# A change to a kernel

A Trainium2 kernel in raw Bass. Each change is traced through the code before it is run; then its result is given, and at the end why.

## The inputs

From the reference program:

~~~python
D_MODEL = 1024
BATCH = 1
SEQ = 2048
DEPTH = 1
N_MIXERS = 4
BLOCK = 128
EPS = 1e-6
SB_HEADS = 16
SB_HEAD_DIM = D_MODEL // SB_HEADS
SB_WIDTH = SB_HEADS * SB_HEAD_DIM
GM_WIDTH = 2 * D_MODEL
GM_CHUNK = 128
GM_GROUPS = 16
CV_WIDTH = 2 * D_MODEL
CV_KERNEL = 31
FX_HEADS = 16
FX_HEAD_DIM = D_MODEL // FX_HEADS
FX_WIDTH = FX_HEADS * FX_HEAD_DIM
kernel_name = "hybrid_sb_gmlp_conv_fox_trunk"
_drawn_inputs = setup_inputs
def setup_inputs(seed: int = 0) -> dict:
    key = jax.random.key(seed)
    ks = iter(jax.random.split(key, 32))
    nA, nB, nC, nD = _layer_counts()
    f32 = jnp.float32
    def nrm(shape, scale):
        return jax.random.normal(next(ks), shape, f32) * scale
    def gain(n, width):
        return 1.0 + nrm((n, width), 0.02)
    d_in = D_MODEL ** -0.5
    return {
        "x": nrm((BATCH, SEQ, D_MODEL), 1.0),
        "a_norm": gain(nA, D_MODEL),
        "a_w_in": nrm((nA, D_MODEL, 4 * SB_WIDTH), d_in),
        "a_w_out": nrm((nA, SB_WIDTH, D_MODEL), SB_WIDTH ** -0.5),
        "b_norm": gain(nB, D_MODEL),
        "b_w_in": nrm((nB, D_MODEL, 3 * GM_WIDTH), d_in),
        "b_v_ln_g": gain(nB, GM_WIDTH),
        "b_v_ln_b": nrm((nB, GM_WIDTH), 0.02),
        "b_w_s": nrm((nB, GM_GROUPS, GM_CHUNK, GM_CHUNK), GM_CHUNK ** -0.5),
        "b_b_s": 1.0 + nrm((nB, GM_GROUPS, GM_CHUNK), 0.1),
        "b_w_out": nrm((nB, GM_WIDTH, D_MODEL), GM_WIDTH ** -0.5),
        "c_norm": gain(nC, D_MODEL),
        "c_w_in": nrm((nC, D_MODEL, 3 * CV_WIDTH), d_in),
        "c_conv_w": nrm((nC, CV_KERNEL, CV_WIDTH), CV_KERNEL ** -0.5),
        "c_conv_b": nrm((nC, CV_WIDTH), 0.02),
        "c_ln_g": gain(nC, CV_WIDTH),
        "c_ln_b": nrm((nC, CV_WIDTH), 0.02),
        "c_w_out": nrm((nC, CV_WIDTH, D_MODEL), CV_WIDTH ** -0.5),
        "d_norm": gain(nD, D_MODEL),
        "d_w_in": nrm((nD, D_MODEL, 4 * FX_WIDTH + FX_HEADS), d_in),
        "d_b_f": 3.0 + nrm((nD, FX_HEADS), 0.5),
        "d_w_out": nrm((nD, FX_WIDTH, D_MODEL), FX_WIDTH ** -0.5),
        "final_norm": 1.0 + nrm((D_MODEL,), 0.02),
    }
def setup_inputs(seed=0):
    import zlib
    import numpy as np
    out = dict(_drawn_inputs(seed))
    spreads = {}
    factors = {'a_norm': 4.658, 'final_norm': 2.825}
    for name, (base, spread) in spreads.items():
        noise = np.random.default_rng([zlib.crc32(name.encode()), seed]).standard_normal(out[name].shape)
        drawn = base * np.exp(spread * noise) if base else spread * noise
        out[name] = __import__('jax').numpy.asarray(drawn.astype(out[name].dtype))
    for name, factor in factors.items():
        out[name] = (out[name] * factor).astype(out[name].dtype)
    return out
~~~

## The kernel

This version passes the check below. Parts that the changes do not touch are left out, as marked.

~~~python
import concourse.bass as bass
from concourse import mybir
from contextlib import ExitStack
F32 = mybir.dt.float32
F32R = mybir.dt.float32r
BF16 = mybir.dt.bfloat16
ALU = mybir.AluOpType
ACT = mybir.ActivationFunctionType
P = 128
S = 2048
D = 1024
H = 16
DH = D // H
KT = D // P
NB = S // P
CH = 512
NC = S // CH
CB = CH // P
EPS = 1e-6
Z_SCALE = DH ** -0.5
F32_BYTES = 4
TILE = KT * P * F32_BYTES
HEAD = S * F32_BYTES
TOP = 229344
AT_W_HI = TOP - TILE
AT_W_LO = TOP - 2 * TILE
AT_KL = AT_W_LO - 3 * HEAD // NC
AT_KH = AT_KL - HEAD
# ... lines 29 to 34 stand in the diff
    return ap.bitcast(F32)
def pass_waits(eng, passed):
    eng.sem_inc(passed, 1)
def rms_chain(nc, dve, chain, count, mean_sq, root, recip, tmp):
    def link(ins):
        nonlocal count
        ins.then_inc(chain, 1)
        count = count + 1
        dve.wait_ge(chain, count)
    link(nc.vector.reciprocal(recip, root))
    link(nc.vector.tensor_tensor(tmp, recip, recip, ALU.mult))
    link(nc.vector.tensor_tensor(tmp, tmp, mean_sq, ALU.mult))
    link(nc.vector.tensor_scalar(tmp, tmp, -0.5, 1.5, ALU.mult, ALU.add))
    link(nc.vector.tensor_tensor(recip, recip, tmp, ALU.mult))
    return count
CHAIN = 5
def phase_norm_and_v(nc, x, xT, a_norm, w_v, w_qkg, v_dram, hT_hi, hT_lo, ident, raw, xT_row, s_tile, s_vout, s_zout,
                     tile0_hi, tile0_lo):
    with ExitStack() as ctx:
        def sb(name, shape, dt):
            return ctx.enter_context(nc.sbuf_tensor(name, shape, dt))
        def pb(name):
            return ctx.enter_context(nc.psum_tensor(name, [P, CH], F32))
        def sem(name):
            return ctx.enter_context(nc.semaphore(name))
        w_hi = sb("wv_hi", [P, KT, CH], F32R)
        w_lo = sb("wv_lo", [P, KT, CH], F32R)
        xt = place(nc, "xt", [P, 2, D], F32, AT_W_LO)
        norm_col = sb("a_norm_col", [P, KT], F32)
        junk = sb("square_junk", [P, D], BF16)
        stg_hi = [sb(f"stage_hi{p}", [P, KT, P], F32R) for p in range(2)]
        stg_lo = [sb(f"stage_lo{p}", [P, KT, P], F32R) for p in range(2)]
        vst = sb("v_stage", [P, 2, CH], F32)
        stat = sb("stat", [P, 2, 4], F32)
        scale = sb("token_scale", [P, NB], F32)
        zeros = sb("zeros", [DH // 2, D // (DH // 2)], F32)
# ... lines 71 to 73 left out
        s_norm = sem("norm_col_loaded")
        s_x = [sem(f"x_loaded{p}") for p in range(2)]
# ... lines 76 to 80 left out
        s_sumsq = sem("sum_squares_ready")
        s_mean = sem("mean_square_ready")
        s_root = sem("root_ready")
# ... lines 84 to 97 left out
        quarter = [slice(2 * q, 2 * q + 2) for q in range(QW)]
        spot = [raw[:, 0, :], raw[:, 1, :], raw[:, 0, :], xt[:, 1, :], raw[:, 1, :], raw[:, 0, :], xt[:, 0, :], xt[:, 1, :]]
        w_raw = [place_n.rearrange("p (k n) -> p k n", k=2) for place_n in spot]
        with nc.Block() as block:
            @block.sync
            def _(sp):
# ... lines 104 to 106 left out
                def load_x(s, p, first=False):
                    if not first:
                        sp.wait_ge(s_sumsq, s - 1)
                    sp.dma_start(xt[:, p, :], x[bass.ds(s * P, P), :]).then_inc(s_x[p], 16)
# ... lines 111 to 115 left out
                sp.dma_start(norm_col[:], a_norm).then_inc(s_norm, 16)
# ... lines 117 to 135 left out
                for n in (6, 7):
                    sp.wait_ge(s_sumsq, NB - 7 + n)
# ... lines 138 to 144 left out
            def _(pool):
# ... lines 146 to 149 left out
                with pool.Fori(0, NB // 2) as i:
                    for p in range(2):
                        pool.wait_ge(s_lo, 2 * i + p + 1)
                        pass_waits(pool, s_passed)
                        nc.gpsimd.tensor_copy(hT_lo[:, :, bass.ts(2 * i + p, P)], as_f32(stg_lo[p][:])).then_inc(s_keep_lo, 1)
            @block.scalar
            def _(act):
                def squares(s, p, first=False):
                    act.wait_ge(s_x[p], 8 * (s - p) + 16)
                    if not first:
                        act.wait_ge(s_sumsq, s)
                    nc.scalar.activation(junk[:], xt[:, p, :], ACT.Square,
                                         accum_out=stat[:, p, 0:1]).then_inc(s_sumsq, 1)
                    act.wait_ge(s_mean, s + 1)
                    nc.scalar.activation(stat[:, p, 2:3], stat[:, p, 1:2], ACT.Sqrt).then_inc(s_root, 1)
# ... lines 165 to 171 left out
                def evacuate(s, p, block_of_s, half, first=False):
# ... lines 173 to 177 left out
                    nc.scalar.activation(vst[:, p, :], vp[p][:], ACT.Copy,
                                         scale=scale[:, bass.ds(block_of_s, 1)]).then_inc(s_vst, 1)
# ... lines 180 to 211 left out
                with act.Fori(0, NB // 2 - 1) as i:
# ... lines 213 to 220 left out
            def _(dve):
                def statistics(s, p):
                    dve.wait_ge(s_sumsq, s + 1)
                    nc.vector.tensor_scalar(stat[:, p, 1:2], stat[:, p, 0:1], 1.0 / D, EPS, ALU.mult, ALU.add).then_inc(s_mean, 1)
                    dve.wait_ge(s_root, s + 1)
                    rms_chain(nc, dve, s_chain, CHAIN * s, stat[:, p, 1:2], stat[:, p, 2:3], scale[:, bass.ds(s, 1)], stat[:, p, 3:4])
                def normed(s, p):
                    dve.wait_ge(s_xT[p], 8 * (s - p) + 16)
                    block = xT_row[:, p, :].rearrange("p (k t) -> p k t", k=KT)
                    nc.vector.tensor_tensor(block, block, norm_col[:].unsqueeze(2).to_broadcast([P, KT, P]),
                                            ALU.mult).then_inc(s_xn, 1)
                def stage_lo(s, p, first=False):
                    if not first:
# ... lines 234 to 237 left out
                def keep_hi(s, p):
                    nc.vector.tensor_copy(hT_hi[:, :, bass.ds(s * P, P)], as_f32(stg_hi[p][:])).then_inc(s_keep_hi, 1)
# ... lines 240 to 243 left out
                dve.wait_ge(s_norm, 16)
# ... lines 245 to 264 left out
                with dve.Fori(2, NB // 2 - 1) as i:
# ... lines 266 to 276 left out
                def reload(s, p, cols):
                    dve.wait_ge(s_v, s - 1)
                    nc.vector.tensor_copy(stg_hi[p][:], as_f32(hT_hi[:, :, cols]))
                    nc.vector.tensor_copy(stg_lo[p][:], as_f32(hT_lo[:, :, cols])).then_inc(s_stage, 1)
                dve.wait_ge(s_keep_hi, NB)
                dve.wait_ge(s_keep_lo, NB)
                reload(NB, 0, slice(0, P))
                for n in range(QW, 2 * QW):
# ... lines 285 to 294 stand in the diff
                nc.vector.tensor_tensor(tile0_lo[:], raw[:, 0, :].rearrange("p (k n) -> p k n", k=KT),
                                        as_f32(tile0_hi[:]), ALU.subtract)
            @block.tensor
            def _(pe):
                def products(p, ks):
                    for k in ks:
                        for n, (a, b) in enumerate(((stg_hi, w_hi), (stg_hi, w_lo), (stg_lo, w_hi))):
                            last = nc.tensor.matmul(vp[p][:], a[p][:, k, :], b[:, k, :],
                                                    start=(k == 0 and n == 0), stop=(k == KT - 1 and n == 2))
                    return last
                def project(s, p, staged, count, leaves=False, arrives=False):
                    pe.wait_ge(staged, count)
                    pe.wait_ge(s_vst, s - 1)
                    for q in range(QW):
                        if arrives:
                            pe.wait_ge(s_wlo, QW + q + 1)
                        last = products(p, range(2 * q, 2 * q + 2))
                        if leaves and q < QW - 1:
                            last.then_inc(s_wused, 1)
                    last.then_inc(s_v, 1)
                for q in range(QW):
                    pe.wait_ge(s_wlo, q + 1)
                    for p in range(2):
                        if q == 0:
                            pe.wait_ge(s_lo, p + 1)
                        last = products(p, range(2 * q, 2 * q + 2))
                        if q == QW - 1:
                            last.then_inc(s_v, 1)
                with pe.Fori(1, NB // 2 - 1) as i:
# ... lines 324 to 331 left out
                for b in range(NB):
                    turned = nc.tensor.transpose(sp_row[b // CB][:, (b % CB) * P:(b % CB + 1) * P],
                                                 scale[:, b:b + 1].to_broadcast([P, P]), ident[:])
                    if b % CB == CB - 1:
                        turned.then_inc(s_srow, 1)
                with pe.Fori(1, NB // 2) as i:
                    for p in range(2):
                        project(NB + 2 * i + p, p, s_stage, 2 * i + p + 1)
def phase_qkg(nc, w_qkg, v_dram, qk_hi, qk_lo, g_dram, dv_dram, hT_hi, hT_lo, raw, scale_row, s_wraw, s_vout,
              s_zout, tile0_hi, tile0_lo, head0, s_chunk, dv_head0, s_dv0, s_out):
    with ExitStack() as ctx:
        def sb(name, shape, dt):
            return ctx.enter_context(nc.sbuf_tensor(name, shape, dt))
        def sem(name):
            return ctx.enter_context(nc.semaphore(name))
        w_raw = raw[:].rearrange("p a (k n) -> p a k n", k=KT)
        w_hi = [tile0_hi, sb("w_hi1", [P, KT, P], F32R)]
        w_lo = [tile0_lo, sb("w_lo1", [P, KT, P], F32R)]
        out_hi = [sb(f"out_hi{h}", [P, NC // 2, CH], F32) for h in range(2)]
        out_lo = [sb(f"out_lo{h}", [P, NC // 2, CH], F32) for h in range(2)]
        va = place(nc, "v_here", [P, D], F32, AT_Q)
        vb = place(nc, "v_next", [P, D], F32, AT_Q + TILE)
        dv = place(nc, "dv_parts", [P, H, 2, DH], F32R, AT_KH)
        pp = [[ctx.enter_context(nc.psum_tensor(f"proj_ps{p}{c}", [P, CH], F32)) for c in range(NC)] for p in range(2)]
# ... lines 356 to 371 left out
        with nc.Block() as block:
            @block.sync
            def _(sp):
# ... lines 375 to 380 left out
                def load_dv(t):
                    sp.dma_start(va[:], v_dram[bass.ds(t * P, P), :]).then_inc(s_va, 16)
                    sp.dma_start(vb[:], v_dram[bass.ds(t * P + 1, P), :]).then_inc(s_va, 16)
# ... lines 384 to 388 left out
                def load(t, p, first=False):
                    if first:
                        sp.wait_ge(s_wlo1, 1)
                    else:
                        sp.wait_ge(s_wlo, t - 1)
                    sp.dma_start(w_raw[:, p, :, :], w_qkg[t + 2]).then_inc(s_wraw[p], 16)
# ... lines 395 to 397 left out
                def store(t):
                    rows = bass.ds(t * P, P)
                    for h in range(2):
                        cols = half_ready(t, h)
                        sp.dma_start(qk_hi[rows, cols], out_hi[h][:].rearrange("p c n -> p (c n)")).then_inc(s_out[h], 16)
                        sp.dma_start(qk_lo[rows, cols], out_lo[h][:].rearrange("p c n -> p (c n)")).then_inc(s_out[h], 16)
                def store_gate(t):
                    for h in range(2):
                        cols = half_ready(t, h)
                        sp.dma_start(g_dram[bass.ds((t - NQK) * P, P), cols],
                                     out_lo[h][:].rearrange("p c n -> p (c n)")).then_inc(s_out[h], 16)
# ... lines 409 to 428 left out
                for h in range(2):
                    sp.wait_ge(s_out[h], 32 * NQK)
# ... lines 431 to 433 left out
                sp.dma_start(as_f32(dv_head0[:]), dv_dram[0]).then_inc(s_dv0, 16)
# ... lines 435 to 455 left out
            def _(pe):
                def tile(t, p, first):
# ... lines 458 to 461 left out
                    for c in range(NC):
                        if not first:
                            pe.wait_ge(s_scaled, NC * (t - 2) + c + 1)
                        cols = slice(c * CH, (c + 1) * CH)
                        for k in range(KT):
                            for n, (a, b) in enumerate(((w_hi, hT_hi), (w_hi, hT_lo), (w_lo, hT_hi))):
                                last = nc.tensor.matmul(pp[p][c][:], a[p][:, k, :], b[:, k, cols],
                                                        start=(k == 0 and n == 0), stop=(k == KT - 1 and n == 2))
                        last.then_inc(s_pp, 1)
# ... lines 471 to 476 left out
            def _(act):
# ... lines 478 to 484 left out
                def dv_hi_of(t, first=False):
                    act.wait_ge(s_dif, t + 1)
                    if not first:
# ... lines 488 to 492 left out
                for p in range(2):
                    dv_hi_of(p, first=(p == 0))
                    tile_hi(p, ACT.Copy)
                with act.Fori(1, NQK // 2) as i:
# ... lines 497 to 499 left out
                with act.Fori(NQK // 2, NT // 2) as i:
# ... lines 501 to 503 left out
            def _(dve):
# ... lines 505 to 511 left out
                def tile_lo(t, p, op, stores):
# ... lines 513 to 516 left out
                    for c in range(NC):
                        h, n = c // (NC // 2), c % (NC // 2)
                        if stores is not None and n == 0:
                            dve.wait_ge(s_out[h], stores)
                        dve.wait_ge(s_pp, NC * t + c + 1)
                        nc.vector.tensor_tensor(out_lo[h][:, n, :], pp[p][c][:], scale_row[:, c * CH:(c + 1) * CH],
                                                ALU.mult).then_inc(s_scaled, 1)
# ... lines 524 to 530 left out
                with dve.Fori(1, NQK // 2) as i:
# ... lines 532 to 535 left out
                with dve.Fori(NQK // 2, NT // 2) as i:
                    for p in range(2):
                        tile_lo(2 * i + p, p, ALU.mult, 16 * (2 * i + p) + 16 * NQK)
def load_chunk(sp, head, qk_hi, qk_lo, j, loaded, with_hi=True, with_lo=True):
    q_t, kh_t, kl_t = head
    cols = slice(j * CH, (j + 1) * CH)
    for half in range(2):
        rows = slice(half * DH, (half + 1) * DH)
        if with_hi:
            sp.dma_start(as_f32(q_t[rows, cols]), (qk_hi, qk_lo)[half][0:DH, cols]).then_inc(loaded, 16)
            sp.dma_start(as_f32(kh_t[rows, cols]), qk_hi[D:D + DH, cols]).then_inc(loaded, 16)
        if with_lo:
            sp.dma_start(as_f32(kl_t[rows, cols]), qk_lo[D:D + DH, cols]).then_inc(loaded, 16)
def head_steps():
    return [(c, j, r) for c in range(NC) for j in range(c, NC) for r in range(CB)]
STEPS = head_steps()
HS = len(STEPS)
PAIR = 2 * HS
LEAD_SCORES = 8
LEAD_SCAN = 6
# ... lines 556 to 562 stand in the diff
        def pb(name):
            return ctx.enter_context(nc.psum_tensor(name, [P, CH], F32))
        def sem(name):
            return ctx.enter_context(nc.semaphore(name))
        q_t = [head0[0], sb("q_parts1", [P, S], F32R)]
        kh_t = [head0[1], sb("k_hi_twice1", [P, S], F32R)]
        kl_t = [head0[2], sb("k_lo_twice1", [P, S], F32R)]
        dv_t = [dv_head0, sb("dv_head1", [P, NB, P], F32R)]
        v_first = place(nc, "v_first_rows", [NB, D], F32, AT_SPARE)
        og_hi = place(nc, "first_o_hi", [P, KT, GT], F32, AT_KL)
        og_lo = place(nc, "first_o_lo", [P, KT, GT], F32, AT_DV)
        gate = place(nc, "first_gate", [P, KT, GT], F32, AT_SPARE)
        u_t = [[sb(f"u{n}_{r}", [P, CH], F32) for r in range(CB)] for n in range(RU)]
# ... lines 576 to 582 stand in the diff
        o_ps = [pb(f"o_ps{n}") for n in range(RO)]
        s_qk = [sem(f"qk_loaded{p}") for p in range(2)]
        s_const = sem("constants_ready")
        s_z = sem("scores_ready")
        s_u = sem("u_ready")
        s_r = sem("scan_ready")
        s_t = sem("turned")
        s_hi = sem("r_hi_ready")
# ... lines 591 to 597 left out
        s_gated = sem("first_group_steps")
# ... lines 599 to 609 left out
        def turn_width(m):
            c, j, r = STEPS[m % HS]
            return (sigma_block(m) + 1) * P if j == c else CH
        with nc.Block() as block:
            @block.sync
            def _(sp):
                def load(h, p):
                    rows = bass.ds(h * DH, DH)
                    krows = bass.ds(h * DH + D, DH)
                    for half in range(2):
                        part = slice(half * DH, (half + 1) * DH)
                        sp.dma_start(as_f32(q_t[p][part, :]), (qk_hi, qk_lo)[half][rows, :]).then_inc(s_qk[p], 16)
                        sp.dma_start(as_f32(kh_t[p][part, :]), qk_hi[krows, :]).then_inc(s_qk[p], 16)
                        sp.dma_start(as_f32(kl_t[p][part, :]), qk_lo[krows, :]).then_inc(s_qk[p], 16)
                def load_v(h, p):
                    sp.dma_start(as_f32(dv_t[p][:]), dv_dram[h]).then_inc(s_dv[p], 16)
                load_chunk(sp, head0, qk_hi, qk_lo, NC - 1, s_chunk[NC - 1], with_hi=False)
                for h in range(2):
                    sp.wait_ge(s_gout[h], 32 * 2 * KT + 16 * KT)
# ... lines 629 to 634 stand in the diff
                    pass_waits(sp, s_passed)
                    rows = bass.ds((2 * pairs + p) * DH, DH)
                    sp.dma_start(o_hi[rows, c * CH:(c + 1) * CH], o_st[c % RO][0:DH, :]).then_inc(s_oout[c % RO], 16)
                    sp.dma_start(o_lo[rows, c * CH:(c + 1) * CH], o_st[c % RO][DH:P, :]).then_inc(s_oout[c % RO], 16)
                with sp.Fori(0, H // 2 - 1) as i:
                    for p in range(2):
                        for c in range(NC):
                            store(i, NC * p + c)
                        load(2 * i + 2 + p, p)
                        load_v(2 * i + 2 + p, p)
                def load_group(part, rows):
                    k = slice(rows.start // P, rows.stop // P)
                    for tile, src in ((gate, g_dram), (og_hi, o_hi), (og_lo, o_lo)):
                        sp.dma_start(tile[:, k, :], src[rows, 0:GT].rearrange("(k p) t -> p k t", p=P)).then_inc(s_group[part], 16)
                for g in range(2 * NC):
                    store(H // 2 - 1, g)
                    if g == NC - 1:
                        for n in range(2):
                            sp.wait_ge(s_oout[n], 32 * (H - 1) * NC // 2)
                        load_group(0, slice(0, (KT - 1) * P))
                    if g == NC:
                        sp.wait_ge(s_oout[0], 32 * ((H - 1) * NC // 2 + 1))
                        load_group(1, slice((KT - 1) * P, D))
            @block.gpsimd
            def _(pool):
                nc.gpsimd.memset(unbroken[:], 1.0).then_inc(s_const, 1)
                pool.wait_ge(s_const, 1)
                nc.gpsimd.affine_select(out=unbroken[:], in_=unbroken[:], compare_op=ALU.is_ge, fill=0.0, base=0,
                                        pattern=[[-1, CH]], channel_multiplier=1).then_inc(s_const, 1)
                for k in range(KT):
                    if k:
                        pool.wait_ge(s_wolo, k)
                    pool.dma_start(wo_raw[:], w_out[k * P:(k + 1) * P, :]).then_inc(s_woraw, 16)
                    pool.wait_ge(s_woraw, 16 * (k + 1))
                    nc.gpsimd.tensor_copy(wo_hi[:, k, :], wo_raw[:]).then_inc(s_wohi, 1)
                    pool.wait_ge(s_wohi, k + 1)
                    nc.gpsimd.tensor_tensor(wo_lo[:, k, :], wo_raw[:], as_f32(wo_hi[:, k, :]), ALU.subtract).then_inc(s_wolo, 1)
                done = 0
                def link(ins):
                    nonlocal done
                    done += 1
                    ins.then_inc(s_gated, 1)
                    pool.wait_ge(s_gated, done)
                pool.wait_ge(s_vT, 1)
                for part, k in enumerate((slice(0, KT - 1), slice(KT - 1, KT))):
                    pool.wait_ge(s_group[part], 48)
                    link(nc.gpsimd.tensor_tensor(og_hi[:, k, :], og_hi[:, k, :], og_lo[:, k, :], ALU.add))
                    blocks = og_hi[:, k, :].rearrange("p k (b t) -> p k b t", t=P)
                    start_v = vT[:, k, 0:GB].unsqueeze(3).to_broadcast([P, k.stop - k.start, GB, P])
                    link(nc.gpsimd.tensor_tensor(blocks, blocks, start_v, ALU.add))
                    link(nc.gpsimd.tensor_tensor(og_hi[:, k, :], og_hi[:, k, :], gate[:, k, :], ALU.mult))
                    link(nc.gpsimd.tensor_copy(first_hi[:, k, :], og_hi[:, k, :]))
                    link(nc.gpsimd.tensor_tensor(first_lo[:, k, :], og_hi[:, k, :], as_f32(first_hi[:, k, :]), ALU.subtract))
            def over_pairs(eng, body):
                body(0, True, False)
                with eng.Fori(1, H // 2 - 1) as i:
# ... lines 691 to 693 left out
            def _(pe):
                def scores(at, m):
                    p, (c, j, r) = (m // HS) % 2, STEPS[m % HS]
                    lo = score_cols(m)
                    tau = slice(c * CH + r * P, c * CH + (r + 1) * P)
                    sig = slice(j * CH + lo, (j + 1) * CH)
                    out = z_ps[m % RZ][:, 0:CH - lo]
                    nc.tensor.matmul(out, q_t[p][:, tau], kh_t[p][:, sig], start=True, stop=False)
                    nc.tensor.matmul(out, q_t[p][:, tau], kl_t[p][:, sig], start=False, stop=True).then_inc(s_z, 1)
                def scores_waits(at, m, first):
                    p = (m // HS) % 2
                    if first and m < NC * CB:
                        if m % CB == 0:
                            pe.wait_ge(s_chunk[m // CB], NLOAD)
# ... lines 708 to 710 left out
                def turn(m):
# ... lines 712 to 714 left out
                    for t in range(turn_width(m) // P):
                        lo = t * P if j == c else 0
                        last = nc.tensor.transpose(t_ps[m % RT][:, t * P:(t + 1) * P],
                                                   u_t[unit][t][:, r * P - lo:(r + 1) * P - lo], ident[:])
                    last.then_inc(s_t, 1)
                def scans_for(m):
                    return m - m % CB + CB
                def weigh(m):
# ... lines 723 to 728 left out
                    last = nc.tensor.matmul(out[:, 0:w], weights, rt_lo[m % RT][:, 0:w], start=False, stop=end)
                    if end:
                        last.then_inc(s_o, 1)
                for m in range(LEAD_SCORES):
                    if m % CB == 0:
                        pe.wait_ge(s_chunk[m // CB], NLOAD)
# ... lines 735 to 741 left out
                for k in range(KT):
                    last = nc.tensor.transpose(o_ps[1][:, k * NB:(k + 1) * NB], v_first[:, k * P:(k + 1) * P], ident[0:NB, 0:NB])
                last.then_inc(s_vturned, 1)
                def pair(at, first, last):
                    for n in range(PAIR):
                        if n % HS == 0:
                            pe.wait_ge(s_dv[n // HS], 16 * (at // PAIR + 1))
                        if n + LEAD_SCORES < PAIR or not last:
                            scores_waits(at, n + LEAD_SCORES, first)
                            scores(at, n + LEAD_SCORES)
                        if n + LEAD_TURN < PAIR or not last:
# ... lines 753 to 758 left out
            def _(act):
                def stick(at, m):
                    w = CH - score_cols(m)
# ... lines 762 to 771 left out
                def empty(at, g, first):
                    c, pairs = g % NC, at // PAIR
                    act.wait_ge(s_o, NC * 2 * pairs + g + 1)
                    if not (first and g < RO):
                        act.wait_ge(s_oout[c % RO], 32 * (NC * pairs + g // RO))
# ... lines 777 to 783 left out
                nc.scalar.activation(vT[:].rearrange("p k b -> p (k b)"), o_ps[1][:, 0:KT * NB], ACT.Copy).then_inc(s_vT, 1)
                def pair(at, first, last):
                    for m in range(LEAD_TURN, PAIR + LEAD_TURN):
                        if m + LEAD_SCAN < PAIR or not last:
                            stick(at, m + LEAD_SCAN)
                        done = chunk_end(m - LEAD_TURN)
                        if done is not None:
                            empty(at, done, first)
                        if m < PAIR or not last:
# ... lines 793 to 795 left out
            def _(dve):
                def scan(at, m):
                    c, j, r = STEPS[m % HS]
                    u = u_t[(m // CB) % RU][r][:, 0:CH - score_cols(m)]
                    start, other, op = 1.0, unbroken[:, 0:CH - score_cols(m)], ALU.max
                    if j != c:
                        other, op = u, ALU.min
                        w = CH - score_cols(m - CB)
# ... lines 804 to 806 left out
                    nc.vector.tensor_tensor_scan(u, u, other, start, ALU.mult, op).then_inc(s_r, 1)
# ... lines 808 to 812 left out
                dve.wait_ge(s_const, 2)
                for m in range(LEAD_SCAN):
                    scan(0, m)
                def pair(at, first, last):
                    for m in range(PAIR):
                        if m + LEAD_SCAN < PAIR or not last:
                            scan(at, m + LEAD_SCAN)
                        lo(at, m)
# ... lines 821 to 827 stand in the diff
        def sem(name):
            return ctx.enter_context(nc.semaphore(name))
# ... lines 830 to 842 stand in the diff
        s_in = [sem(f"group_loaded{p}") for p in range(2)]
        s_x = [sem(f"x_again_loaded{b}") for b in range(GB)]
        s_sum = sem("o_sums")
        s_gated = sem("gated")
# ... lines 847 to 852 stand in the diff
        s_root = sem("y_root")
# ... lines 854 to 872 stand in the diff
                    sp.wait_ge(s_oout[n], 32 * H * NC // 2)
                load(2, 0)
                for b in range(GB):
                    load_x(1, b, False)
                def ahead(t, p):
                    sp.wait_ge(s_mlo, t - 2)
                    load(t, p)
                    for b in range(GB):
                        load_x(t - 1, b, False)
                with sp.Fori(1, NG // 2 - 1) as i:
                    ahead(2 * i + 1, 1)
                    ahead(2 * i + 2, 0)
                ahead(NG - 1, 1)
                for b in range(GB):
# ... lines 887 to 895 stand in the diff
                        if not first:
                            pe.wait_ge(s_res, GB * (t - 2) + b + 1)
                        tok = slice(b * P, (b + 1) * P)
                        for f in range(2):
                            cols = slice(f * CH, (f + 1) * CH)
                            for k in range(KT):
# ... lines 902 to 924 stand in the diff
                    n = GB * t + b
                    dve.wait_ge(s_y, n + 1)
                    dve.wait_ge(s_x[b], 16 * (t + 1))
                    for f in range(2):
# ... lines 929 to 942 stand in the diff
                    gate(2 * i + 2, 0)
                    for b in range(GB):
                        finish(2 * i + 1, 1, b)
# ... lines 946 to 953 stand in the diff
                    act.wait_ge(s_gated, t)
                    nc.scalar.activation(m_hi[p][:], oa[:, p], ACT.Copy).then_inc(s_mhi, 1)
                def finish(t, b, first=False):
                    n = GB * t + b
                    act.wait_ge(s_res, n + 1)
                    if not first:
                        act.wait_ge(s_sumsq, n)
                    nc.scalar.activation(junk[:], xt[:, b, :], ACT.Square, accum_out=stat[:, b, 0:1]).then_inc(s_sumsq, 1)
                    act.wait_ge(s_mean, n + 1)
                    nc.scalar.activation(stat[:, b, 2:3], stat[:, b, 1:2], ACT.Sqrt).then_inc(s_root, 1)
                    act.wait_ge(s_out, n + 1)
                    act.dma_start(out[bass.ds(t * GT + b * P, P), :], xt[:, b, :]).then_inc(s_stored[b], 16)
                hi(1, 1)
                for b in range(GB):
                    finish(0, b, first=(b == 0))
                with act.Fori(0, NG // 2 - 1) as i:
                    act.wait_ge(s_y, 2 * GB * i + GB)
                    hi(2 * i + 2, 0)
                    for b in range(GB):
                        finish(2 * i + 1, b)
# ... lines 974 to 981 stand in the diff
    v_dram = scratch("v_rows", [S + 1, D], F32)
    qk_hi = scratch("qk_hi_cols", [2 * D, S], F32)
    qk_lo = scratch("qk_lo_cols", [2 * D, S], F32)
    g_dram = scratch("gate_cols", [D, S], F32)
    dv_dram = scratch("dv_parts_dram", [H, P, NB, P], F32)
    o_hi = scratch("o_hi_cols", [D, S], F32)
    o_lo = scratch("o_lo_cols", [D, S], F32)
    with ExitStack() as ctx:
        def sem(name):
            return ctx.enter_context(nc.semaphore(name))
        ident = ctx.enter_context(nc.sbuf_tensor("ident", [P, P], F32))
        tile0_hi = place(nc, "w_hi0", [P, KT, P], F32R, AT_W_HI)
        tile0_lo = place(nc, "w_lo0", [P, KT, P], F32R, AT_W_LO)
        head0 = [place(nc, name, [P, S], F32R, offset)
                 for name, offset in (("q_parts0", AT_Q), ("k_hi_twice0", AT_KH), ("k_lo_twice0", AT_KL))]
# ... lines 997 to 1002 stand in the diff
        s_chunk = [sem(f"first_chunk_loaded{j}") for j in range(NC)]
        s_dv = [sem(f"dv_loaded{p}") for p in range(2)]
        s_gout = [sem(f"half_tile_stored{h}") for h in range(2)]
        s_oout = [sem(f"o_stored{n}") for n in range(RO)]
        with ExitStack() as projections:
            hT_hi = projections.enter_context(nc.sbuf_tensor("hT_hi", [P, KT, S], F32R))
            hT_lo = projections.enter_context(nc.sbuf_tensor("hT_lo", [P, KT, S], F32R))
            raw = projections.enter_context(nc.sbuf_tensor("w_raw", [P, 2, D], F32))
            xT_row = projections.enter_context(nc.sbuf_tensor("x_T_then_scale_row", [P, 2, D], F32))
            phase_norm_and_v(nc, x, xT, a_norm, w_v, w_qkg, v_dram, hT_hi, hT_lo, ident, raw, xT_row, s_tile, s_vout,
                             s_zout, tile0_hi, tile0_lo)
            phase_qkg(nc, w_qkg, v_dram, qk_hi, qk_lo, g_dram, dv_dram, hT_hi, hT_lo, raw,
                      xT_row[:].rearrange("p a n -> p (a n)"), s_tile, s_vout, s_zout, tile0_hi, tile0_lo, head0, s_chunk,
                      dv_head0, s_dv[0], s_gout)
        vT = ctx.enter_context(nc.sbuf_tensor("v_first_T", [P, KT, NB], F32))
# ... lines 1018 to 1025 stand in the diff
    from concourse.bass_utils import run_bass_kernel_spmd
    w_in = np.asarray(inputs["a_w_in"])[0]
    w_v = w_in[:, 2 * D:3 * D].reshape(KT, P, D // CH, CH).transpose(2, 1, 0, 3)
    w_qkg = np.concatenate([w_in[:, :2 * D], w_in[:, 3 * D:]], axis=1).reshape(KT, P, 3 * KT, P).transpose(2, 1, 0, 3)
    x = np.ascontiguousarray(np.asarray(inputs["x"])[0, ::-1])
    arrays = {
        "in_x": x,
        "in_xT": np.ascontiguousarray(x.reshape(NB, P, KT, P).transpose(0, 3, 2, 1)),
        "in_a_norm": np.ascontiguousarray(np.asarray(inputs["a_norm"])[0].reshape(KT, P).T),
# ... lines 1035 to 1037 left out
        "in_final_norm": np.ascontiguousarray(np.asarray(inputs["final_norm"])),
# ... lines 1039 to 1041 left out
    out = nc.dram_tensor("out", (S, D), F32, kind="ExternalOutput").ap()
# ... lines 1043 to 1045 left out
~~~

## The check

Each version is built for the chip and then run in the instruction-level simulator with its race detector on. The run must end, and the outputs must be finite and agree with the reference within bounds. A version can fail by a data race, a semaphore race, a deadlock, NaN or inf, wrong values, a read of memory that it has not written, or a refusal by the build. The simulator fills memory that was never written with NaN and refuses most reads of bytes that still belong to an earlier tile.

## Change 1, to the kernel above

~~~diff
--- before.py
+++ after.py
@@ -29,6 +29,7 @@
 AT_Q = AT_KH - HEAD
 AT_DV = AT_Q - HEAD
 AT_SPARE = AT_DV - HEAD
+AT_GATE1 = AT_SPARE - HEAD
 def place(nc, name, shape, dt, offset):
     return nc.alloc_sbuf_tensor_at(name, shape, dt, offset=offset)
 def as_f32(ap):
@@ -285,10 +286,12 @@
                     lo_w(n)
                 reload(NB + 1, 1, slice(P, 2 * P))
                 nc.vector.memset(zeros[:], 0.0).then_inc(s_zero, 1)
+                reload(NB + 2, 0, slice(2 * P, 3 * P))
                 for c in range(NC):
                     dve.wait_ge(s_srow, c + 1)
                     nc.vector.tensor_copy(xT_row[:].rearrange("p a n -> p (a n)")[:, c * CH:(c + 1) * CH], sp_row[c][:])
-                with dve.Fori(1, NB // 2) as i:
+                reload(NB + 3, 1, slice(3 * P, 4 * P))
+                with dve.Fori(2, NB // 2) as i:
                     for p in range(2):
                         reload(NB + 2 * i + p, p, bass.ts(2 * i + p, P))
                 dve.wait_ge(s_tile0, 1)
@@ -556,7 +559,7 @@
 LEAD_TURN = 3
 RU, RZ, RT, RO = 4, 2, 4, 2
 def phase_attention(nc, qk_hi, qk_lo, v_dram, dv_dram, g_dram, w_out, o_hi, o_lo, wo_hi, wo_lo, ident, vT, head0,
-                    s_chunk, dv_head0, s_dv, s_gout, s_oout, first_hi, first_lo):
+                    s_chunk, dv_head0, s_dv, s_gout, s_oout, first_hi, first_lo, gate1, s_gate1):
     with ExitStack() as ctx:
         def sb(name, shape, dt):
             return ctx.enter_context(nc.sbuf_tensor(name, shape, dt))
@@ -576,7 +579,7 @@
         rt_hi = [sb(f"r_turned_hi{n}", [P, CH], F32R) for n in range(RT)]
         rt_lo = [sb(f"r_turned_lo{n}", [P, CH], F32R) for n in range(RT)]
         o_st = [sb(f"o_stage{n}", [P, CH], F32) for n in range(RO)]
-        wo_raw = sb("w_out_raw", [P, D], F32)
+        wo_raw = place(nc, "w_out_raw", [P, D], F32, TOP - TILE)
         unbroken = sb("unbroken", [P, CH], F32)
         z_ps = [pb(f"z_ps{n}") for n in range(RZ)]
         t_ps = [pb(f"turn_ps{n}") for n in range(RT)]
@@ -629,6 +632,7 @@
                 sp.dma_start(v_first[:], v_dram[0:S, :].rearrange("(b p) n -> b p n", p=P)[:, 0, :]).then_inc(s_vfirst, 16)
                 load(1, 1)
                 load_v(1, 1)
+                sp.dma_start(gate1[:], g_dram.rearrange("(k p) t -> p k t", p=P)[:, :, GT:2 * GT]).then_inc(s_gate1, 16)
                 def store(pairs, g):
                     c, p = g % NC, g // NC
                     sp.wait_ge(s_ost, NC * 2 * pairs + g + 1)
@@ -821,7 +825,7 @@
                 over_pairs(dve, pair)
 GB = 2
 GT = GB * P
-def phase_output(nc, x, final_norm, o_hi, o_lo, g_dram, out, wo_hi, wo_lo, vT, s_oout, first_hi, first_lo):
+def phase_output(nc, x, final_norm, o_hi, o_lo, g_dram, out, wo_hi, wo_lo, vT, s_oout, first_hi, first_lo, gate1, s_gate1):
     with ExitStack() as ctx:
         def sb(name, shape, dt):
             return ctx.enter_context(nc.sbuf_tensor(name, shape, dt))
@@ -830,13 +834,14 @@
         NG = S // GT
         oa = sb("o_part_hi", [P, 2, KT, GT], F32)
         ob = sb("o_part_lo", [P, 2, KT, GT], F32)
-        gt = sb("gate", [P, 2, KT, GT], F32)
+        gt = [sb("gate0", [P, KT, GT], F32), gate1]
+        norm_row = sb("final_norm_row", [P, D], F32)
         m_hi = [first_hi, sb("gated_hi1", [P, KT, GT], F32R)]
         m_lo = [first_lo, sb("gated_lo1", [P, KT, GT], F32R)]
         xt = sb("x_again", [P, GB, D], F32)
-        norm_row = sb("final_norm_row", [P, D], F32)
         junk = sb("square_junk2", [P, D], BF16)
         stat = sb("stat2", [P, GB, 5], F32)
+        last_sum = sb("last_block_sum", [P, 1], F32)
         yp = [[[ctx.enter_context(nc.psum_tensor(f"y_ps{p}{b}{f}", [P, CH], F32)) for f in range(2)]
                for b in range(GB)] for p in range(2)]
         s_norm = sem("final_norm_loaded")
@@ -847,6 +852,8 @@
         s_mhi = sem("gated_hi_ready")
         s_mlo = sem("gated_lo_ready")
         s_y = sem("y_ready")
+        s_half = sem("last_block_half_ready")
+        s_halfres = sem("last_block_half_residual")
         s_res = sem("residual_added")
         s_sumsq = sem("y_sum_squares")
         s_mean = sem("y_mean_square")
@@ -854,19 +861,20 @@
         s_chain = sem("y_rms_chain")
         s_out = sem("out_ready")
         s_stored = [sem(f"out_stored{b}") for b in range(GB)]
+        s_last = sem("last_columns_stored")
         with nc.Block() as block:
             @block.sync
             def _(sp):
-                sp.dma_start(norm_row[:], final_norm.rearrange("(a n) -> a n", a=1).to_broadcast([P, D])).then_inc(s_norm, 16)
-                def load(t, p):
-                    for tile, src in ((oa, o_hi), (ob, o_lo), (gt, g_dram)):
-                        sp.dma_start(tile[:, p, :, :],
-                                     src.rearrange("(k p) t -> p k t", p=P)[:, :, bass.ds(t * GT, GT)]).then_inc(s_in[p], 16)
+                def load(t, p, with_gate=True):
+                    sources = [(oa[:, p], o_hi), (ob[:, p], o_lo)] + [(gt[p][:], g_dram)] * with_gate
+                    for tile, src in sources:
+                        sp.dma_start(tile, src.rearrange("(k p) t -> p k t", p=P)[:, :, bass.ds(t * GT, GT)]).then_inc(s_in[p], 16)
                 def load_x(t, b, first):
                     if not first:
                         sp.wait_ge(s_stored[b], 16 * t)
                     sp.dma_start(xt[:, b, :], x[bass.ds(t * GT + b * P, P), :]).then_inc(s_x[b], 16)
-                load(1, 1)
+                load(1, 1, with_gate=False)
+                sp.dma_start(norm_row[:], final_norm.rearrange("(a n) -> a n", a=1).to_broadcast([P, D])).then_inc(s_norm, 16)
                 for b in range(GB):
                     load_x(0, b, True)
                 for n in range(2):
@@ -887,9 +895,10 @@
                     load_x(NG - 1, b, False)
                 for b in range(GB):
                     sp.wait_ge(s_stored[b], 16 * NG)
+                sp.wait_ge(s_last, 16)
             @block.tensor
             def _(pe):
-                def group(t, p, first):
+                def group(t, p, first, last_group=False):
                     if not (first and p == 0):
                         pe.wait_ge(s_mlo, t)
                     for b in range(GB):
@@ -902,23 +911,30 @@
                                 for n, (a, w) in enumerate(((m_hi, wo_hi), (m_hi, wo_lo), (m_lo, wo_hi))):
                                     last = nc.tensor.matmul(yp[p][b][f][:], a[p][:, k, tok], w[:, k, cols],
                                                             start=(k == 0 and n == 0), stop=(k == KT - 1 and n == 2))
+                            if last_group and b == GB - 1 and f == 0:
+                                last.then_inc(s_half, 1)
                         last.then_inc(s_y, 1)
                 for p in range(2):
                     group(p, p, True)
-                with pe.Fori(1, NG // 2) as i:
+                with pe.Fori(1, NG // 2 - 1) as i:
                     for p in range(2):
                         group(2 * i + p, p, False)
+                group(NG - 2, 0, False)
+                group(NG - 1, 1, False, last_group=True)
             @block.vector
             def _(dve):
                 def gate(t, p):
-                    dve.wait_ge(s_in[p], 24 * (t + p))
+                    if p == 1:
+                        dve.wait_ge(s_in[p], 24 * (t + 1) - 16)
+                    else:
+                        dve.wait_ge(s_in[p], 24 * t)
                     nc.vector.tensor_tensor(oa[:, p], oa[:, p], ob[:, p], ALU.add).then_inc(s_sum, 1)
                     dve.wait_ge(s_sum, 2 * t - 1)
                     blocks = oa[:, p].rearrange("p k (b t) -> p k b t", t=P)
                     start_v = vT[:, :, bass.ds(t * GB, GB)].unsqueeze(3).to_broadcast([P, KT, GB, P])
                     nc.vector.tensor_tensor(blocks, blocks, start_v, ALU.add).then_inc(s_sum, 1)
                     dve.wait_ge(s_sum, 2 * t)
-                    nc.vector.tensor_tensor(oa[:, p], oa[:, p], gt[:, p], ALU.mult).then_inc(s_gated, 1)
+                    nc.vector.tensor_tensor(oa[:, p], oa[:, p], gt[p][:], ALU.mult).then_inc(s_gated, 1)
                     dve.wait_ge(s_mhi, t)
                     nc.vector.tensor_tensor(m_lo[p][:], oa[:, p], as_f32(m_hi[p][:]), ALU.subtract).then_inc(s_mlo, 1)
                 def finish(t, p, b):
@@ -929,14 +945,29 @@
                         cols = slice(f * CH, (f + 1) * CH)
                         last = nc.vector.tensor_tensor(xt[:, b, cols], yp[p][b][f][:], xt[:, b, cols], ALU.add)
                     last.then_inc(s_res, 1)
+                    norm_block(n, b)
+                def finish_last(p, b):
+                    n = GB * NG - 1
+                    dve.wait_ge(s_x[b], 16 * NG)
+                    dve.wait_ge(s_half, 1)
+                    nc.vector.tensor_tensor(xt[:, b, 0:CH], yp[p][b][0][:], xt[:, b, 0:CH], ALU.add).then_inc(s_halfres, 1)
+                    dve.wait_ge(s_y, n + 1)
+                    nc.vector.tensor_tensor(xt[:, b, CH:D], yp[p][b][1][:], xt[:, b, CH:D], ALU.add).then_inc(s_res, 1)
+                    dve.wait_ge(s_sumsq, n + 2)
+                    nc.vector.tensor_tensor(stat[:, b, 0:1], stat[:, b, 0:1], last_sum[:], ALU.add).then_inc(s_halfres, 1)
+                    dve.wait_ge(s_halfres, 2)
+                    norm_block(n, b, halves=True)
+                def norm_block(n, b, halves=False):
                     dve.wait_ge(s_sumsq, n + 1)
                     nc.vector.tensor_scalar(stat[:, b, 1:2], stat[:, b, 0:1], 1.0 / D, EPS, ALU.mult, ALU.add).then_inc(s_mean, 1)
                     dve.wait_ge(s_root, n + 1)
                     rms_chain(nc, dve, s_chain, CHAIN * n, stat[:, b, 1:2], stat[:, b, 2:3], stat[:, b, 3:4], stat[:, b, 4:5])
-                    nc.vector.scalar_tensor_tensor(xt[:, b, :], xt[:, b, :], stat[:, b, 3:4], norm_row[:],
-                                                   ALU.mult, ALU.mult).then_inc(s_out, 1)
+                    for cols in (slice(0, CH), slice(CH, D)) if halves else (slice(0, D),):
+                        nc.vector.scalar_tensor_tensor(xt[:, b, cols], xt[:, b, cols], stat[:, b, 3:4], norm_row[:, cols],
+                                                       ALU.mult, ALU.mult).then_inc(s_out, 1)
+                dve.wait_ge(s_gate1, 16)
+                gate(1, 1)
                 dve.wait_ge(s_norm, 16)
-                gate(1, 1)
                 for b in range(GB):
                     finish(0, 0, b)
                 with dve.Fori(0, NG // 2 - 1) as i:
@@ -946,8 +977,8 @@
                     gate(2 * i + 3, 1)
                     for b in range(GB):
                         finish(2 * i + 2, 0, b)
-                for b in range(GB):
-                    finish(NG - 1, 1, b)
+                finish(NG - 1, 1, 0)
+                finish_last(1, 1)
             @block.scalar
             def _(act):
                 def hi(t, p):
@@ -974,8 +1005,19 @@
                     hi(2 * i + 3, 1)
                     for b in range(GB):
                         finish(2 * i + 2, b)
-                for b in range(GB):
-                    finish(NG - 1, b)
+                finish(NG - 1, 0)
+                n, b = GB * NG - 1, GB - 1
+                act.wait_ge(s_halfres, 1)
+                act.wait_ge(s_sumsq, n)
+                nc.scalar.activation(junk[:, 0:CH], xt[:, b, 0:CH], ACT.Square, accum_out=last_sum[:]).then_inc(s_sumsq, 1)
+                act.wait_ge(s_res, n + 1)
+                nc.scalar.activation(junk[:, CH:D], xt[:, b, CH:D], ACT.Square, accum_out=stat[:, b, 0:1]).then_inc(s_sumsq, 1)
+                act.wait_ge(s_mean, n + 1)
+                nc.scalar.activation(stat[:, b, 2:3], stat[:, b, 1:2], ACT.Sqrt).then_inc(s_root, 1)
+                for f in range(2):
+                    cols = slice(f * CH, (f + 1) * CH)
+                    act.wait_ge(s_out, n + 1 + f)
+                    act.dma_start(out[n * P:(n + 1) * P, cols], xt[:, b, cols]).then_inc(s_stored[b] if f == 0 else s_last, 16)
 def stick_breaking_layer(nc, x, xT, a_norm, w_v, w_qkg, w_out, final_norm, out):
     def scratch(name, shape, dt):
         return nc.dram_tensor(name, shape, dt, kind="Internal").ap()
@@ -997,6 +1039,8 @@
         dv_head0 = place(nc, "dv_head0", [P, NB, P], F32R, AT_DV)
         first_hi = place(nc, "gated_hi0", [P, KT, GT], F32R, AT_Q)
         first_lo = place(nc, "gated_lo0", [P, KT, GT], F32R, AT_KH)
+        gate1 = place(nc, "gate1", [P, KT, GT], F32, AT_GATE1)
+        s_gate1 = sem("gate1_loaded")
         s_tile = [sem(f"w_tile_loaded{p}") for p in range(2)]
         s_vout = [sem(f"v_stored{p}") for p in range(2)]
         s_zout = sem("zero_row_stored")
@@ -1018,8 +1062,8 @@
         wo_hi = ctx.enter_context(nc.sbuf_tensor("wo_hi", [P, KT, D], F32R))
         wo_lo = ctx.enter_context(nc.sbuf_tensor("wo_lo", [P, KT, D], F32R))
         phase_attention(nc, qk_hi, qk_lo, v_dram, dv_dram, g_dram, w_out, o_hi, o_lo, wo_hi, wo_lo, ident, vT, head0,
-                        s_chunk, dv_head0, s_dv, s_gout, s_oout, first_hi, first_lo)
-        phase_output(nc, x, final_norm, o_hi, o_lo, g_dram, out, wo_hi, wo_lo, vT, s_oout, first_hi, first_lo)
+                        s_chunk, dv_head0, s_dv, s_gout, s_oout, first_hi, first_lo, gate1, s_gate1)
+        phase_output(nc, x, final_norm, o_hi, o_lo, g_dram, out, wo_hi, wo_lo, vT, s_oout, first_hi, first_lo, gate1, s_gate1)
 def kernel(**inputs):
     import numpy as np
     import concourse.bacc as bacc
~~~

### Trace

1. The hunks, in order.
 - `AT_GATE1 = AT_SPARE - HEAD`, a new fixed address.
 - DVE in the first phase: `reload(NB + 2, 0, ...)` goes before the row copies and `reload(NB + 3, 1, ...)` after them; the Fori starts at 2. Touches `stg_hi/lo`, `s_v`, `s_stage`.
 - Attention: `wo_raw` is placed at TOP - TILE; SP loads `gate1` from `g_dram` and increments `s_gate1`.
 - Output: `gt` becomes a list of `gate0` and `gate1`, `norm_row` moves, `last_sum` is new; `s_half`, `s_halfres`, `s_last` are new.
 - SP: `load(1, 1, with_gate=False)`, the norm load after it, and a final wait on `s_last`.
 - PE: the loop is shortened, two groups are peeled, `s_half` is added.
 - DVE: the `s_in` thresholds change, `finish_last` and `norm_block` are new. ACT: the last block is done in halves.

2. Reload order. Can `reload(18, 0)` wait for ever? It waits `s_v >= 17`, the end of product 16. PE's closing loop starts at `NB + 2*1 + 0` = 18, and only the `sp_row` transposes stand just before it, so products 16 and 17 come before the transposes. The lines holding them are left out. Before the change DVE reached the `s_srow` wait having supplied only reloads 16 and 17, the `lo_w` steps and the memset, and PE got past product 17 on those. All of them still precede `reload(18, 0)`, so 17 arrives. `reload(19, 1)` needs 18, which is product 17, earlier in PE order than the transposes.

3. Stage counts. Reloads 16, 17, 18, 19 give `s_stage` 1 to 4. The Fori at i=2 gives 5 and 6, at i=7 gives 15 and 16. PE waits `2 * i + p + 1`: 3 and 4 at i=1, 5 and 6 at i=2, 16 at the end. Columns `slice(2P, 3P)` and `slice(3P, 4P)` equal the old `bass.ts(2, P)` and `bass.ts(3, P)`. The overwritten staging slots were last read by products 16 and 17, which the `s_v` waits cover; `s_keep_hi` and `s_keep_lo` at NB cover the copies out.

4. Addresses. TILE = 4096, HEAD = 8192. AT_W_HI = 225248, AT_W_LO = 221152, AT_KL = 215008, AT_KH = 206816, AT_Q = 198624, AT_DV = 190432, AT_SPARE = 182240, AT_GATE1 = 174048. `gate1` holds 8*256*4 = 8192 bytes and ends exactly at AT_SPARE.

5. Does the attention stack run into `gate1`? From the stack's base: ident 512, vT 512, wo_hi and wo_lo 65536, four second-head tiles 32768, u 32768, rt 16384, o_st 4096, unbroken 2048: 154624 bytes. The base is not printed. With a 16384-byte reserve at the bottom it would end at 171008, 3040 below `gate1`; with `wo_raw` still on the stack it would reach 175104, so moving it is what makes room under that assumption. From base 0 there is more space. The printed lines give no overlap.

6. What of `wo_raw` at 225248..229344? Those bytes were `tile0_hi`, read by PE in the projection phase and finished when that Block ends. Head 0's `kl` tile and `og_hi` end at 215008 + 8192 = 223200, below it. Pool waits `s_woraw` before reading and `s_wolo` before reloading. `unbroken` slides down 4096 to relative 152576..154624, inside the old `w_lo1` (152064..156160), which no store DMA reads.

7. May the `gate1` DMA overwrite bytes that projection stores still read? With a 16 KiB base, `out_hi` and `out_lo` overlap 174048..182240. The projection phase waits `s_out[h]` at 32 * NQK, which closes the `out_hi` stores; `sp.wait_ge(s_gout[h], 32 * 2 * KT + 16 * KT)` precedes the new load on SP and counts every store of both kinds. The same wait means that `g_dram` has been written in full: the Trainium skill's page on DMA says that the full semaphore count means the data has landed.

8. Output layout from the base: 66560 shared, oa to 82944, ob to 99328, gate0 to 107520, norm_row to 111616, m_hi1 to 119808, m_lo1 to 128000, xt to 136192, junk to 138240, then stat and last_sum. `o_st`, whose last stores may be in flight, was at 148480..152576, clear of all of it. `gate1` also lies above.

9. `s_in` counts. p=1: the first load posts 32, then 48 for each of t=3, 5, 7, giving 80, 128, 176; `24 * (t + 1) - 16` gives 32, 80, 128, 176. p=0: t=2, 4, 6 give 48, 96, 144 = 24t. Each later load waits `s_mlo >= t - 2`, after the multiply that reads `gt[p]` for t-2. For t=1, `dve.wait_ge(s_gate1, 16)` comes first in DVE order, so `gate1` is complete before the first read. The norm load still precedes its `s_norm` wait's user.

10. PE. `Fori(1, 3)` covers t=2..5, then 6 and 7. In the last group `s_half` rides on the last matmul of b=1, f=0, and `s_y` on the last of f=1, so they are different instructions. `s_y` still reaches 16. Can DVE's read of `yp[1][1][0]` collide with PE writing f=1? Each `[P, CH]` F32 tile is 2048 bytes, one bank; eight tiles fill eight banks. The Trainium skill's PSUM page makes the collision per bank and quadrant, so different banks are clean.

11. Last block, n=15, DVE: `s_x[1] >= 128` (eight loads), `s_half >= 1`, add columns 0:512, `s_halfres` 1; `s_y >= 16`, add the rest, `s_res` 16; `s_sumsq >= 17`. ACT: after `finish(7, 0)` `s_sumsq` is 15. It waits `s_halfres >= 1`, squares the half into `last_sum` (16), waits `s_res >= 16`, squares the other into `stat[:, 1, 0:1]` (17). No circle.

12. Are the halves ordered? The waits at 17 cover both accumulator outputs before DVE's sum; `s_halfres >= 2` covers the sum before `tensor_scalar`. ACT's `s_mean >= 16` then precedes Sqrt. `junk` halves are disjoint, and the earlier full write is covered by `s_sumsq >= 15`. The old reader of `stat[:, 1, 0:1]`, block 13, was covered when ACT passed `s_mean >= 14`. ACT's second increment of `s_sumsq` cannot satisfy an earlier wait wrongly.

13. Final scaling. The two `scalar_tensor_tensor` raise `s_out` to 16 and 17; ACT waits `n + 1 + f` = 16, 17 and stores the matching columns to rows 1920..2047. The column pairs are disjoint, and ACT's squares finished before DVE overwrites. `s_stored[1]` reaches 128 = 16*NG and `s_last` 16, both awaited by SP. Chain counts start at 75 and end at 80, as before.

14. Operands: all DVE pairs are SBUF with SBUF, or one PSUM input; `norm_block` is defined before it is called. The riskiest new access is the `gate1` DMA over old output staging, closed by the `s_gout` wait; the unprinted stack base is the remaining doubt. Forecast: the version should pass.

Verdict before the run: it passes the check (chance of passing: 89 in 100).

### Result

The version passed the check.

## Why change 1 passed

A near version failed with a data race:

~~~text
RaceCondition: Single-core race (core 0)
WRITE(final_norm_row_57) without proper synchronization with prior op READ(k_lo_twice0_53) which is PE instruction #3104, but this WRITE is only synchronized with PE instructions through #3088. The current op is SDMA packets on HWDGE queue of SP (qSPDynamicHW) engines 0,1,2,3,4,5,6,7,8,9,10,11,12,13,14,15 (#227 on engine 0).
Prior Instruction I-2435 :  PE Matmult out=[dt.float32@z_ps1_set:[[512, 128], [1, 512]]] in=[dt.float32r@k_lo_twice0_53_set+512:[[2048, 128], [1, 512]], dt.float32r@q_parts0_51_set+384:[[2048, 128], [1, 128]]] start_tensor_calc=False stop_tensor_calc=True tile_size=(128, 128) tile_position=(0, 0)  update:S[scores_ready]++1
[cut]
~~~

From that version to this one (the hunks that bear on the fault; 5 others are left out):

~~~diff
--- before.py
+++ after.py
@@ -30,6 +30,5 @@
 AT_DV = AT_Q - HEAD
 AT_SPARE = AT_DV - HEAD
-AT_GATE1 = TOP - HEAD
-AT_NORM = AT_GATE1 - TILE
+AT_GATE1 = AT_SPARE - HEAD
 def place(nc, name, shape, dt, offset):
     return nc.alloc_sbuf_tensor_at(name, shape, dt, offset=offset)
@@ -581,5 +580,5 @@
         rt_lo = [sb(f"r_turned_lo{n}", [P, CH], F32R) for n in range(RT)]
         o_st = [sb(f"o_stage{n}", [P, CH], F32) for n in range(RO)]
-        wo_raw = sb("w_out_raw", [P, D], F32)
+        wo_raw = place(nc, "w_out_raw", [P, D], F32, TOP - TILE)
         unbroken = sb("unbroken", [P, CH], F32)
         z_ps = [pb(f"z_ps{n}") for n in range(RZ)]
@@ -634,6 +633,5 @@
                 load(1, 1)
                 load_v(1, 1)
-                sp.dma_start(norm_row[:], final_norm.rearrange("(a n) -> a n", a=1).to_broadcast([P, D])).then_inc(s_early, 16)
-                sp.dma_start(gate1[:], g_dram.rearrange("(k p) t -> p k t", p=P)[:, :, GT:2 * GT]).then_inc(s_early, 16)
+                sp.dma_start(gate1[:], g_dram.rearrange("(k p) t -> p k t", p=P)[:, :, GT:2 * GT]).then_inc(s_gate1, 16)
                 def store(pairs, g):
                     c, p = g % NC, g // NC
@@ -838,4 +836,5 @@
         ob = sb("o_part_lo", [P, 2, KT, GT], F32)
         gt = [sb("gate0", [P, KT, GT], F32), gate1]
+        norm_row = sb("final_norm_row", [P, D], F32)
         m_hi = [first_hi, sb("gated_hi1", [P, KT, GT], F32R)]
         m_lo = [first_lo, sb("gated_lo1", [P, KT, GT], F32R)]
@@ -875,4 +875,5 @@
                     sp.dma_start(xt[:, b, :], x[bass.ds(t * GT + b * P, P), :]).then_inc(s_x[b], 16)
                 load(1, 1, with_gate=False)
+                sp.dma_start(norm_row[:], final_norm.rearrange("(a n) -> a n", a=1).to_broadcast([P, D])).then_inc(s_norm, 16)
                 for b in range(GB):
                     load_x(0, b, True)
@@ -1038,7 +1040,6 @@
         first_hi = place(nc, "gated_hi0", [P, KT, GT], F32R, AT_Q)
         first_lo = place(nc, "gated_lo0", [P, KT, GT], F32R, AT_KH)
-        norm_row = place(nc, "final_norm_row", [P, D], F32, AT_NORM)
         gate1 = place(nc, "gate1", [P, KT, GT], F32, AT_GATE1)
-        s_early = sem("final_norm_and_gate1_loaded")
+        s_gate1 = sem("gate1_loaded")
         s_tile = [sem(f"w_tile_loaded{p}") for p in range(2)]
         s_vout = [sem(f"v_stored{p}") for p in range(2)]
~~~

The easiest break was placing early loads on bytes that attention still reads. The deciding rule, from the code and the message: a DMA write must be ordered after every earlier read of the same bytes.

In the near version, `AT_NORM` was TOP - HEAD - TILE = 217056, so `norm_row` covered 217056..221152. Head 0's `k_lo_twice0` covers 215008..223200. The SP queue issued the `norm_row` load inside attention, after `load_v(1, 1)`, while PE was still computing scores. The message names that pair: PE instruction #3104 reads 512 floats from element 512, which is bytes 217056..219104, and the write was ordered only through #3088. `gate1` at 221152 likewise overlapped the tile's last 2048 bytes; the part of the message shown does not report this.

In this version `AT_GATE1 = AT_SPARE - HEAD` puts `gate1` at 174048..182240, just below `AT_SPARE` and so below every fixed tile of head 0. `place(nc, "w_out_raw", [P, D], F32, TOP - TILE)` takes `wo_raw` off the stack. `norm_row` is an `sb` tile of the output phase and is loaded there, after attention. The older stores from bytes under `gate1` are closed by `sp.wait_ge(s_gout[h], 32 * 2 * KT + 16 * KT)`, which precedes the load.

The trace in hindsight. The forecast was right. Steps 4, 5 and 7 decided it: `gate1` lies below the fixed tiles, above the attention stack if the reserve is 16384 bytes, and is written after the projection stores. Step 8 closes `norm_row`. Recounted: 154624 bytes, an end at 171008, a margin of 3040; `s_in` 32, 80, 128, 176; `s_sumsq` 17; chain 75 to 80. Step 2 rests on left-out PE lines for the place of products 16 and 17, and step 5 on an unprinted base. The pass settles both for the simulator; no run on a chip is shown. The trace did not spell out that head 0's key tile is live during the early load, the hazard of the near version.

To carry over. When a load is moved into an earlier phase at a fixed address, compute its byte range against every tile, fixed or on the stack, that the earlier phase still reads, and find the wait that orders the load after those reads.
